# Re-ordering the dense FFN's first and last steps across the PE, ACT and DVE queues, with the final hidden transpose evacuated in two chunk halves

A Trainium2 kernel in raw Bass, reviewed for correctness before it was run.

## The reference

~~~python
import jax, jax.numpy as jnp
from jax import lax
import numpy as np
D_MODEL = 1024
BATCH = 1
SEQ = 256
DEPTH = 2
N_MIXERS = 2
N_RET_LAYERS = (DEPTH + 1) // 2
N_CONV_LAYERS = DEPTH // 2
RET_HEADS = D_MODEL // 256
RET_QK_DIM = D_MODEL // RET_HEADS
RET_V_DIM = 2 * D_MODEL // RET_HEADS
RET_CHUNK = 128
ROPE_BASE = 10000.0
CONV_WIDTH = 31
FF_DIM = 7 * D_MODEL // 2
N_EXPERTS = 8
TOP_K = 2
EPS = 1e-6
kernel_name = "hybrid_retention_conformer_moe"
def rmsnorm(x, g):
    xf = x.astype(jnp.float32)
    y = xf * lax.rsqrt(jnp.mean(xf * xf, axis=-1, keepdims=True) + EPS) * g.astype(jnp.float32)
    return y.astype(x.dtype)
def rope(t, positions):
    half = t.shape[-1] // 2
    inv = ROPE_BASE ** (-jnp.arange(half, dtype=jnp.float32) / half)
    ang = positions.astype(jnp.float32)[..., None] * inv
    c = jnp.cos(ang)[:, :, None, :]
    s = jnp.sin(ang)[:, :, None, :]
    t1, t2 = t[..., :half], t[..., half:]
    return jnp.concatenate([t1 * c - t2 * s, t2 * c + t1 * s], axis=-1)
def chunkwise_retention(q, k, v):
    B, S, H, _ = q.shape
    C = RET_CHUNK
    N = S // C
    log_gamma = jnp.log1p(-(2.0 ** (-5.0 - jnp.arange(H, dtype=jnp.float32))))
    idx = jnp.arange(C, dtype=jnp.float32)
    rel = idx[:, None] - idx[None, :]
    decay = jnp.where(rel[None] >= 0,
                      jnp.exp(jnp.maximum(rel, 0.0)[None] * log_gamma[:, None, None]), 0.0)
    xi = jnp.exp((idx + 1.0)[None, :] * log_gamma[:, None])
    zeta = jnp.exp((C - 1.0 - idx)[None, :] * log_gamma[:, None])
    gamma_c = jnp.exp(C * log_gamma)
    def to_chunks(t):
        return t.reshape(B, N, C, H, t.shape[-1]).transpose(1, 0, 3, 2, 4)
    def step(state, inp):
        qc, kc, vc = inp
        scores = jnp.einsum('bhcd,bhmd->bhcm', qc, kc) * decay[None]
        intra = jnp.einsum('bhcm,bhmv->bhcv', scores, vc)
        cross = jnp.einsum('bhcd,bhdv->bhcv', qc, state) * xi[None, :, :, None]
        new_state = state * gamma_c[None, :, None, None] + jnp.einsum(
            'bhmd,bhmv->bhdv', kc * zeta[None, :, :, None], vc)
        return new_state, intra + cross
    state0 = jnp.zeros((B, H, q.shape[-1], v.shape[-1]), jnp.float32)
    _, out = lax.scan(step, state0, (to_chunks(q), to_chunks(k), to_chunks(v)))
    return out.transpose(1, 0, 3, 2, 4).reshape(B, S, H, v.shape[-1])
def retention_mixer(h, positions, w_in, w_out):
    B, S, _ = h.shape
    proj = h @ w_in
    qk_w = RET_HEADS * RET_QK_DIM
    v_w = RET_HEADS * RET_V_DIM
    q = proj[..., :qk_w]
    k = proj[..., qk_w:2 * qk_w]
    v = proj[..., 2 * qk_w:2 * qk_w + v_w]
    g = proj[..., 2 * qk_w + v_w:]
    q = rope(q.reshape(B, S, RET_HEADS, RET_QK_DIM).astype(jnp.float32), positions)
    k = rope(k.reshape(B, S, RET_HEADS, RET_QK_DIM).astype(jnp.float32), positions) * (RET_QK_DIM ** -0.5)
    v = v.reshape(B, S, RET_HEADS, RET_V_DIM).astype(jnp.float32)
    o = chunkwise_retention(q, k, v)
    mu = jnp.mean(o, axis=-1, keepdims=True)
    var = jnp.mean(jnp.square(o - mu), axis=-1, keepdims=True)
    o = ((o - mu) * lax.rsqrt(var + EPS)).reshape(B, S, v_w).astype(h.dtype)
    return (jax.nn.silu(g) * o) @ w_out
def conv_module(h, w_pw1, b_pw1, w_dw, b_dw, ln_g, ln_b, w_pw2, b_pw2):
    a = h @ w_pw1 + b_pw1
    u = a[..., :D_MODEL] * jax.nn.sigmoid(a[..., D_MODEL:])
    u = lax.conv_general_dilated(
        u, w_dw[:, None, :], window_strides=(1,), padding=[(CONV_WIDTH - 1, 0)],
        dimension_numbers=('NWC', 'WIO', 'NWC'), feature_group_count=D_MODEL) + b_dw
    uf = u.astype(jnp.float32)
    mu = jnp.mean(uf, axis=-1, keepdims=True)
    var = jnp.mean(jnp.square(uf - mu), axis=-1, keepdims=True)
    un = ((uf - mu) * lax.rsqrt(var + EPS) * ln_g.astype(jnp.float32) + ln_b.astype(jnp.float32)).astype(h.dtype)
    return jax.nn.silu(un) @ w_pw2 + b_pw2
def swiglu(h, w_gu, w_down):
    gu = h @ w_gu
    return (jax.nn.silu(gu[..., :FF_DIM]) * gu[..., FF_DIM:]) @ w_down
def moe_swiglu(h, w_router, w_gu, w_down):
    logits = (h @ w_router).astype(jnp.float32)
    top_vals, top_idx = lax.top_k(logits, TOP_K)
    gates = jax.nn.softmax(top_vals, axis=-1)
    comb = jnp.sum(jax.nn.one_hot(top_idx, N_EXPERTS, dtype=jnp.float32) * gates[..., None],
                   axis=-2).astype(h.dtype)
    y = jnp.zeros_like(h)
    for e in range(N_EXPERTS):
        y = y + comb[..., e:e + 1] * swiglu(h, w_gu[e], w_down[e])
    return y
def setup_inputs(seed: int = 0) -> dict:
    key = jax.random.key(seed)
    ks = jax.random.split(key, 20)
    f32 = jnp.float32
    D, F, E = D_MODEL, FF_DIM, N_EXPERTS
    ret_in = 2 * RET_HEADS * RET_QK_DIM + 2 * RET_HEADS * RET_V_DIM
    ret_v = RET_HEADS * RET_V_DIM
    def nrm(k, shape, fan_in):
        return jax.random.normal(k, shape, f32) * (fan_in ** -0.5)
    def gain(k, shape):
        return 1.0 + 0.02 * jax.random.normal(k, shape, f32)
    def bias(k, shape):
        return 0.02 * jax.random.normal(k, shape, f32)
    return {
        "x": jax.random.normal(ks[0], (BATCH, SEQ, D), f32),
        "positions": jnp.broadcast_to(jnp.arange(SEQ, dtype=jnp.int32)[None, :], (BATCH, SEQ)),
        "norm_mix_g": gain(ks[1], (DEPTH, D)),
        "norm_ffn_g": gain(ks[2], (DEPTH, D)),
        "final_norm_g": gain(ks[3], (D,)),
        "ret_w_in": nrm(ks[4], (N_RET_LAYERS, D, ret_in), D),
        "ret_w_out": nrm(ks[5], (N_RET_LAYERS, ret_v, D), ret_v),
        "conv_w_pw1": nrm(ks[6], (N_CONV_LAYERS, D, 2 * D), D),
        "conv_b_pw1": bias(ks[7], (N_CONV_LAYERS, 2 * D)),
        "conv_w_dw": nrm(ks[8], (N_CONV_LAYERS, CONV_WIDTH, D), CONV_WIDTH),
        "conv_b_dw": bias(ks[9], (N_CONV_LAYERS, D)),
        "conv_ln_g": gain(ks[10], (N_CONV_LAYERS, D)),
        "conv_ln_b": bias(ks[11], (N_CONV_LAYERS, D)),
        "conv_w_pw2": nrm(ks[12], (N_CONV_LAYERS, D, D), D),
        "conv_b_pw2": bias(ks[13], (N_CONV_LAYERS, D)),
        "ffn_w_gu": nrm(ks[14], (N_RET_LAYERS, D, 2 * F), D),
        "ffn_w_down": nrm(ks[15], (N_RET_LAYERS, F, D), F),
        "moe_w_router": nrm(ks[16], (N_CONV_LAYERS, D, E), D),
        "moe_w_gu": nrm(ks[17], (N_CONV_LAYERS, E, D, 2 * F), D),
        "moe_w_down": nrm(ks[18], (N_CONV_LAYERS, E, F, D), F),
    }
def reference(x, positions, norm_mix_g, norm_ffn_g, final_norm_g, ret_w_in, ret_w_out,
              conv_w_pw1, conv_b_pw1, conv_w_dw, conv_b_dw, conv_ln_g, conv_ln_b,
              conv_w_pw2, conv_b_pw2, ffn_w_gu, ffn_w_down, moe_w_router, moe_w_gu, moe_w_down):
    h = x
    for i in range(DEPTH):
        j = i // N_MIXERS
        hn = rmsnorm(h, norm_mix_g[i])
        if i % N_MIXERS == 0:
            h = h + retention_mixer(hn, positions, ret_w_in[j], ret_w_out[j])
        else:
            h = h + conv_module(hn, conv_w_pw1[j], conv_b_pw1[j], conv_w_dw[j], conv_b_dw[j],
                                conv_ln_g[j], conv_ln_b[j], conv_w_pw2[j], conv_b_pw2[j])
        hn = rmsnorm(h, norm_ffn_g[i])
        if i % 2 == 0:
            h = h + swiglu(hn, ffn_w_gu[j], ffn_w_down[j])
        else:
            h = h + moe_swiglu(hn, moe_w_router[j], moe_w_gu[j], moe_w_down[j])
    return rmsnorm(h, final_norm_g)
_drawn_inputs = setup_inputs
def setup_inputs(seed=0):
    import zlib
    import numpy as np
    out = dict(_drawn_inputs(seed))
    spreads = {}
    factors = {'final_norm_g': 9.07,
     'conv_b_pw1': 3.942,
     'conv_ln_g': 2.844,
     'conv_ln_b': 6.661,
     'conv_b_pw2': 4.827}
    for name, (base, spread) in spreads.items():
        noise = np.random.default_rng([zlib.crc32(name.encode()), seed]).standard_normal(out[name].shape)
        drawn = base * np.exp(spread * noise) if base else spread * noise
        out[name] = __import__('jax').numpy.asarray(drawn.astype(out[name].dtype))
    for name, factor in factors.items():
        out[name] = (out[name] * factor).astype(out[name].dtype)
    return out
~~~

## The kernel before

This version passed the check below.

Parts that the change does not touch are left out, as marked.

~~~python
import numpy as np
import concourse.bass as bass
from concourse import mybir
from contextlib import ExitStack
SEQ, D, P = 256, 1024, 128
TILES = SEQ // P
HEADS, DQK, DV = 4, 256, 512
FF, NE = 3584, 8
TAPS = 31
EPS = 1e-6
BANK = 512
DC = D // P
RAW, SPLIT = 6, 3
BLK = 2048
STEPS = FF // BANK
STEP_BLOCKS = 6
B_OUT = 2 * (6 * D // BANK)
B_FFN = B_OUT + 2 * D // 256
B_PW1 = B_FFN + STEPS * STEP_BLOCKS
B_PW2 = B_PW1 + 8
B_MOE = B_PW2 + 4
PAD = TAPS - 1
PHASE = (PAD + SEQ) // 2
FULL, HALF_FULL = 1, 2
FEW, WIDE = 3, 4
MOE_BLOCKS = STEPS * STEP_BLOCKS
HALF = P // 2
VECTOR_CHUNKS = 4
GROUPS = 2 * (DC - VECTOR_CHUNKS)
EARLY_GROUPS = 5
SHIFTS = (TAPS + 1) // 2
QUARTER = D // 4
SOLO, MAINS, SIDE = 3, 4, 7
B_MAIN = B_MOE + SOLO * MOE_BLOCKS
S_MAIN = STEPS + SOLO * STEPS
MIXED = 8
ROUND = STEPS + 2
def trunk(nc, x, positions, norm_mix_g, norm_ffn_g, final_norm_g, ret_w_in, ret_w_out, conv_w_pw1,
# ... lines 39 to 41 left out
    ALU, ACT, AX = mybir.AluOpType, mybir.ActivationFunctionType, mybir.AxisListType
    ctx = ExitStack()
    with ctx:
# ... lines 45 to 92 left out
        S = at("S", [P, 2, 384], f32, r_at + 8192)
# ... lines 94 to 151 left out
        z_rows = nc.dram_tensor("z_rows", (SEQ + 1, D), f32, kind="Internal").ap()
        table = nc.dram_tensor("slot_table", (2 * NE * P, 1), f32, kind="Internal").ap()
# ... lines 154 to 176 left out
        X = [xx[:, :, 0, :], xx[:, :, 1, :], xb0, xb1]
        bank = [ctx.enter_context(nc.psum_tensor(f"bank{i}", [P, BANK], f32)) for i in range(8)]
        def sem(name):
            return ctx.enter_context(nc.semaphore(name))
# ... lines 181 to 186 left out
        L = {n: sem(f"ld_{n}") for n in ("x0", "x1", "pos", "gain0", "gain1", "gain2", "gain3", "gain4", "mats", "ident",
                                         "freq", "decay", "small", "wdw", "bias2", "wr", "route")}
        ss_done = sem("ss_done")
        ms_done = sem("ms_done")
        rstd_done = sem("rstd_done")
        mhalf_set = sem("mhalf_set")
        one_set = sem("one_set")
        gain_ps = sem("gain_ps")
        z_done = sem("z_done")
        zT_done = sem("zT_done")
        xh_done = sem("xh_done")
        xl_done = sem("xl_done")
        ang_done = sem("ang_done")
        trig_done = sem("trig_done")
        acc_free = sem("acc_free")
        half_down = sem("half_down")
        qkT_done = sem("qkT_done")
        qTc = sem("qTc")
        kTc = sem("kTc")
        s_ps = sem("s_ps")
        s_sb = sem("s_sb")
        o_ps = sem("o_ps")
        o_free = sem("o_free")
        gr_var = sem("gr_var")
        gr_rstd = sem("gr_rstd")
        gated = sem("gated")
        oT_ps = sem("oT_ps")
        oTh_done = sem("oTh_done")
        oTl_done = sem("oTl_done")
        res_done = sem("res_done")
        silu_done = sem("silu_done")
        hid_done = sem("hid_done")
        hT_ps = sem("hT_ps")
        hTh_done = sem("hTh_done")
        hTl_done = sem("hTl_done")
        small_ps = sem("small_ps")
        small_sb = sem("small_sb")
        sig_done = sem("sig_done")
        u_done = sem("u_done")
        early_mats = sem("early_mats")
        late_mats = sem("late_mats")
        phases_done = sem("phases_done")
        tap_done = sem("tap_done")
        tap_seq = sem("tap_seq")
        y_pe = sem("y_pe")
        pad_set = sem("pad_set")
        y_done = sem("y_done")
        mu_ps = sem("mu_ps")
        yc_done = sem("yc_done")
        sq_done = sem("sq_done")
        var_ps = sem("var_ps")
        var_sb = sem("var_sb")
        lnr_done = sem("lnr_done")
        lnd_done = sem("lnd_done")
        lnb_ps = sem("lnb_ps")
        yn_done = sem("yn_done")
        vh_done = sem("vh_done")
        vl_done = sem("vl_done")
        identr_done = sem("identr_done")
        hT32_done = sem("hT32_done")
        hT32b_done = sem("hT32b_done")
        lg_ps = sem("lg_ps")
        lg_max = sem("lg_max")
        ex_done = sem("ex_done")
        sel_done = sem("sel_done")
        rank_ps = sem("rank_ps")
        plan_done = sem("plan_done")
        moe_set = sem("moe_set")
        gather2_ps = sem("gather2_ps")
# ... lines 256 to 308 left out
        QKT = [6, 7, 0, 1, 2, 3, 4, 5]
        OB = [0, 2, 0, 0]
        DOWN_R = [[bank[2], bank[3]], [bank[4], bank[5]]]
        DOWN = [[bank[4], bank[5]], [bank[6], bank[7]]]
# ... lines 313 to 316 left out
        SCAT = bank[4:8]
        SCAT_MAIN = [bank[1], bank[4], bank[3], bank[5]]
        ROWS_MAIN = [bank[0], bank[2]]
        SCAT_LAST = [bank[0], bank[2], bank[4], bank[5]]
        SIDE_BANKS = [bank[1], bank[3]]
        SIDE_DOWN = [[bank[6], bank[7]], [bank[1], bank[3]]]
        SCAT_SIDE = [bank[6], bank[7], bank[1], bank[3]]
        SIDE_ROWS = [b[:, :].rearrange("p (c t n) -> p c t n", c=2, t=2) for b in SCAT_SIDE]
        FIRST_RING = [(B_MOE + i) % RAW for i in range(RAW)] + [RAW + i for i in range(len(spare))]
# ... lines 326 to 343 left out
        PARTS = 3
# ... lines 345 to 364 left out
        def _(sp):
# ... lines 366 to 381 left out
            def cols(w, half, col):
                return w[half * 512:(half + 1) * 512, bass.ds(col, BANK)].rearrange("(c p) n -> p c n", p=P)
            def rows(w, row):
                return w[bass.ds(row, 256), :].rearrange("(c p) n -> p c n", p=P)
            for n in range(12):
# ... lines 387 to 425 left out
            def solo(x, e):
                wg, wd = expert(moe_w_gu, x), expert(moe_w_down, x)
                gu(wg, B_MOE, 0, STEPS * e)
                def step(i):
                    gu(wg, B_MOE + 4, i + 1, STEPS * e + i)
                    down(wd, B_MOE + 8, i, STEPS * e + i)
# ... lines 432 to 600 left out
        def _(act):
# ... lines 602 to 698 left out
            squares(1)
            act.dma_start(gains[:, 1, :], norm_ffn_g[1].partition_broadcast(P)).then_inc(L["gain3"], 16)
            def silu(s, before, tiles, scaled=False):
                act.wait_ge(pe_done, before)
                if s is not None:
                    act.wait_ge(hid_done, 2 * s)
                for t in range(tiles):
                    if scaled:
                        act.wait_ge(rstd_done, 4)
                        last = nc.scalar.activation(sgate[:, t, :], bank[t][:, :], ACT.Silu, scale=rstd[:, t:t + 1])
                    else:
                        last = nc.scalar.activation(sgate[:, t, :], bank[t][:, :], ACT.Silu)
                last.then_inc(silu_done, 2)
            def hTh_evac(s, tiles):
                act.wait_ge(hT_ps, 2 * s)
                for t in range(tiles):
                    last = nc.scalar.activation(hTh[:, :, t, :],
                                                bank[2 + t][:, :].rearrange("p (c n) -> p c n", c=4), ACT.Copy)
                last.then_inc(hTh_done, 1)
            def step(base, s, six):
                hi(base, six)
                hi(base + 1, six)
                hTh_evac(s, TILES)
                hi(base + 2, six)
                hi(base + 3, six)
                hi(base + 4, six)
                silu(s, base + 2 + 6 * six, TILES, True)
                hi(base + 5, six)
            hi(B_FFN + 2)
            hi(B_FFN + 3)
            hi(B_FFN + 4)
            silu(None, B_FFN + 2, TILES, True)
            hi(B_FFN + 5)
            hTh_evac(1, TILES)
            hi(B_FFN + 6)
            hi(B_FFN + 7)
            hi(B_FFN + 8)
            silu(1, B_FFN + 6, TILES, True)
            hi(B_FFN + 9)
            with act.Fori(0, STEPS - 2) as i:
                step(B_FFN + 10, i + 2, i)
            hi(B_PW1 - 2)
            hTh_evac(STEPS, TILES)
            hi(B_PW1 - 1)
            hi(B_PW1)
            squares(2)
            hi(B_PW1 + 1)
            xh_evac(2)
            act.dma_start(wr[:, :, :], moe_w_router[0].rearrange("(c p) e -> p c e", p=P)).then_inc(L["wr"], 16)
            act.dma_start(route[:, :], c_route.partition_broadcast(P)).then_inc(L["route"], 16)
            def gate_sigmoid(q):
                act.wait_ge(pe_done, B_PW1 + 2 * q + 2)
                for m in range(2):
                    c = 2 * q + m
                    nc.scalar.activation(sig(c), bank[pw1_bank(q) + 2 + m][:, 0:SEQ], ACT.Sigmoid,
                                         bias=smallT[:, 4 * DC + c:4 * DC + c + 1]).then_inc(sig_done, 1)
            def group_mat(g, shares=(0, TAPS + 1)):
                for j in range(*shares):
                    last = nc.scalar.activation(group_mats[g][:, j * HALF:(j + 1) * HALF], fold[:, 0:HALF], ACT.Copy,
                                                scale=group_taps[:, g, j:j + 1])
                if shares[1] == TAPS + 1:
                    last.then_inc(late_mats, 1)
            def split_phases(c):
                act.wait_ge(u_done, c + 1)
                act.wait_ge(pad_set, GROUPS + 1)
                for h in range(2):
                    g = 2 * (c - VECTOR_CHUNKS) + h
                    for r in range(2):
                        last = nc.scalar.activation(phases[g][r * HALF:(r + 1) * HALF, PAD // 2:PHASE],
                                                    y[h * HALF:(h + 1) * HALF, c, r:SEQ:2], ACT.Copy)
                last.then_inc(phases_done, 1)
            def tap_out(c):
                act.wait_ge(tap_done, 2 * (c - VECTOR_CHUNKS) + 2)
                for h in range(2):
                    g = 2 * (c - VECTOR_CHUNKS) + h
                    for part in range(2):
                        lanes = slice(part * HALF, (part + 1) * HALF)
                        last = nc.scalar.activation(y[h * HALF:(h + 1) * HALF, c, 1 - part:SEQ:2],
# ... lines 777 to 897 left out
            def gate_out(s, before):
                act.wait_ge(pe_done, before)
                act.wait_ge(hid_done, 2 * s)
                act.wait_ge(hT_ps, 2 * s)
                nc.scalar.activation(gate_in, bank[0][:, :], ACT.Copy).then_inc(silu_done, 1)
            def up_out(before):
                act.wait_ge(pe_done, before)
                nc.scalar.activation(up_in, bank[2][:, :], ACT.Copy).then_inc(hid_done, 1)
            def gate_silu(s):
                act.wait_ge(hT_ps, 2 * s + 1)
                nc.scalar.activation(gateT, bank[0][:, 0:2 * P].rearrange("p (c n) -> p c n", c=4),
                                     ACT.Silu).then_inc(silu_done, 1)
            def hidT_hi(s):
                act.wait_ge(hid_done, 2 * s)
                nc.scalar.activation(hT[:, :, 0, HALF:P], hidT, ACT.Copy).then_inc(hTh_done, 1)
            def few_front(e):
                six, done = STEPS * e, STEPS * e + STEPS
# ... lines 915 to 951 left out
            def hidden_hi(s, kind):
                if kind == FEW:
                    act.wait_ge(hid_done, hids(s))
                    nc.scalar.activation(hT[:, :, 0, HALF:P], hidT, ACT.Copy).then_inc(hTh_done, 1)
                else:
                    hTh_evac(s, 1)
            def gates(s, before, kind):
                act.wait_ge(pe_done, before)
                act.wait_ge(hid_done, hids(s))
                if kind == FEW:
                    act.wait_ge(hT_ps, 2 * s)
                    nc.scalar.activation(gate_in, bank[0][:, :], ACT.Copy).then_inc(silu_done, 1)
                else:
                    nc.scalar.activation(sgate[:, 0, :], bank[0][:, :], ACT.Silu).then_inc(silu_done, 3)
            def ups(s, before, kind):
                if kind == FEW:
                    up_out(before)
                    act.wait_ge(hT_ps, 2 * s + 1)
                    nc.scalar.activation(gate_sum, halves_of(bank[0])[0], ACT.Copy).then_inc(silu_done, 1)
            def ups_folded(s, before, kind):
                if kind == FEW:
                    up_out(before)
                    act.wait_ge(hT_ps, 2 * s + 1)
                    nc.scalar.activation(gateT, bank[0][:, 0:2 * P].rearrange("p (c n) -> p c n", c=4),
                                         ACT.Silu).then_inc(silu_done, 2)
            def turned(s, kind):
                if kind == FEW:
                    act.wait_ge(hid_done, hids(s) + 2)
                    nc.scalar.activation(gateT, gate_sum, ACT.Silu).then_inc(silu_done, 1)
                    act.wait_ge(hT_ps, 2 * s + 2)
                    nc.scalar.activation(up_sum, halves_of(bank[2])[0], ACT.Copy).then_inc(hid_done, 1)
            def mixed_steps(i, w, kind):
# ... lines 984 to 1146 left out
        def _(dve):
# ... lines 1148 to 1152 left out
            def lo(base, six=0):
# ... lines 1154 to 1157 left out
                nc.vector.tensor_tensor(wlo[base % SPLIT][:, :], ring[home(base, six)][:, :],
                                        whi[base % SPLIT][:, :].bitcast(f32), ALU.subtract).then_inc(lo_done, 1)
            def mean_square(k, t):
                dve.wait_ge(ss_done, 2 * k + t + 1)
# ... lines 1162 to 1175 left out
            def xl_evac(k, tiles=range(TILES)):
                for t in tiles:
                    for q in range(2):
                        dve.wait_ge(xh_done, 4 * k + 2 * t + q + 1)
                        nc.vector.tensor_tensor(xl[:, 4 * q:4 * q + 4, t, :],
                                                bank[2 * t + q][:, :].rearrange("p (c n) -> p c n", c=4),
                                                xh[:, 4 * q:4 * q + 4, t, :].bitcast(f32),
                                                ALU.subtract).then_inc(xl_done, 1)
            def normalise_first(t):
                dve.wait_ge(gain_ps, 1)
# ... lines 1186 to 1204 left out
            MAGIC = 12582912.0
# ... lines 1206 to 1213 left out
            PI = 3.1415925
# ... lines 1215 to 1256 left out
            def head(h):
# ... lines 1258 to 1266 left out
                for t in range(TILES):
                    m = 2 * h + t
                    nc.vector.scalar_tensor_tensor(o[:, h, t, :], bank[OB[h] + t][:, :], mv[:, m, 0:1], sg[:, h, t, :],
                                                   ALU.subtract, ALU.mult).then_inc(o_free, 1)
            def oTl_evac(h):
                for t in range(TILES):
                    dve.wait_ge(oTh_done, 2 * h + t + 1)
                    nc.vector.tensor_tensor(oTl[:, 4 * h:4 * h + 4, t * P:(t + 1) * P],
                                            bank[6 + t][:, :].rearrange("p (c n) -> p c n", c=4),
                                            oTh[:, 4 * h:4 * h + 4, t * P:(t + 1) * P].bitcast(f32),
                                            ALU.subtract).then_inc(oTl_done, 1)
            decayed(0)
            decayed(1)
# ... lines 1280 to 1333 left out
            def hidden_scaled(s, used):
                dve.wait_ge(pe_done, used)
                dve.wait_ge(silu_done, 2 * s + 2)
                for t in range(TILES):
                    last = nc.vector.scalar_tensor_tensor(hid[:, t, :], bank[2 + t][:, :], rstd[:, t:t + 1], sgate[:, t, :],
                                                          ALU.mult, ALU.mult)
                last.then_inc(hid_done, 2)
            def hidden(s, used, tiles):
                dve.wait_ge(pe_done, used)
                dve.wait_ge(silu_done, 2 * s + 2)
                for t in range(tiles):
                    last = nc.vector.tensor_tensor(hid[:, t, :], bank[2 + t][:, :], sgate[:, t, :], ALU.mult)
                last.then_inc(hid_done, 2)
            def hTl_evac(s, tiles):
                dve.wait_ge(hTh_done, s)
                for t in range(tiles):
                    last = nc.vector.tensor_tensor(hTl[:, :, t, :], bank[2 + t][:, :].rearrange("p (c n) -> p c n", c=4),
                                                   hTh[:, :, t, :].bitcast(f32), ALU.subtract)
                last.then_inc(hTl_done, 1)
            def step(base, s, six):
                lo(base, six)
                lo(base + 1, six)
# ... lines 1356 to 1359 left out
            def vl(c):
                dve.wait_ge(vh_done, c + 1)
                nc.vector.tensor_tensor(xl[:, c, :, :], y[:, c, :].rearrange("p (t n) -> p t n", t=TILES),
                                        xh[:, c, :, :].bitcast(f32), ALU.subtract).then_inc(vl_done, 1)
            for b in range(2, 6):
                lo(B_FFN + b)
                if b == 4:
                    hidden_scaled(0, B_FFN + 4)
            def group_tables():
                for h in range(2):
                    of = slice(h * HALF, (h + 1) * HALF)
                    for r in range(2):
                        lanes = slice(r * HALF, (r + 1) * HALF)
                        nc.vector.tensor_copy(
                            group_taps[lanes, h:GROUPS:2, 1 - r:TAPS + 1 - r],
                            wdwT[of, :].rearrange("p (k c) -> p c k", c=DC)[:, VECTOR_CHUNKS:DC, :])
                        nc.vector.tensor_copy(group_bias[lanes, h:GROUPS:2], smallT[of, VECTOR_CHUNKS:DC])
                nc.vector.memset(group_taps[0:HALF, :, 0:1], 0.0)
                own(nc.vector.memset(group_taps[HALF:P, :, TAPS:TAPS + 1], 0.0))
            def early_mat(g):
                nc.vector.tensor_tensor(group_mats[g][:, :].rearrange("p (j n) -> p j n", n=HALF),
                                        fold[:, 0:HALF].unsqueeze(1).to_broadcast([P, TAPS + 1, HALF]),
                                        group_taps[:, g, :].unsqueeze(2).to_broadcast([P, TAPS + 1, HALF]),
                                        ALU.mult).then_inc(early_mats, 1)
            dve.wait_ge(pe_done, B_FFN)
            group_tables()
            early_mat(0)
            hTl_evac(1, TILES)
            for b in range(6, 10):
                lo(B_FFN + b)
                early_mat(b - 5)
            hidden_scaled(1, B_FFN + 8)
            with dve.Fori(0, STEPS - 2) as i:
                step(B_FFN + 10, i + 2, i)
            lo(B_PW1 - 2)
            hTl_evac(STEPS, TILES)
            lo(B_PW1 - 1)
            lo(B_PW1)
            residual(2, B_PW1)
            xl_evac(2)
            for b in range(1, 4):
                lo(B_PW1 + b)
            dve.wait_ge(small_sb, 2)
            dve.wait_ge(pad_set, 1)
            def glu(q):
                for m in range(2):
                    c = 2 * q + m
                    dve.wait_ge(sig_done, c + 1)
                    u = uT[:, c, PAD:PAD + SEQ] if c < VECTOR_CHUNKS else y[:, c, :]
                    nc.vector.scalar_tensor_tensor(u, bank[pw1_bank(q) + m][:, 0:SEQ],
                                                   smallT[:, 3 * DC + c:3 * DC + c + 1], sig(c),
                                                   ALU.add, ALU.mult).then_inc(u_done, 1)
            done = [0] * VECTOR_CHUNKS
            count = [0]
            def tap(c, k):
                if k:
                    dve.wait_ge(tap_seq, done[c])
                else:
                    dve.wait_ge(u_done, c + 1)
                w = wdwT[:, k * DC + c:k * DC + c + 1]
                if k == 0:
                    ins = nc.vector.tensor_scalar(y[:, c, :], uT[:, c, 0:SEQ], w, smallT[:, c:c + 1], ALU.mult, ALU.add)
                else:
                    ins = nc.vector.scalar_tensor_tensor(y[:, c, :], uT[:, c, k:k + SEQ], w, y[:, c, :], ALU.mult, ALU.add)
                ins.then_inc(tap_seq, 1)
                count[0] += 1
                done[c] = count[0]
            glu(0)
            lo(B_PW1 + 4)
            for k in range(7):
                if k == 4:
# ... lines 1431 to 1464 left out
            for c in range(DC):
                nc.vector.tensor_tensor(y[:, c, :], y[:, c, :], bank[0][:, 0:SEQ], ALU.subtract).then_inc(yc_done, 1)
            dve.wait_ge(var_ps, 1)
            for t in range(TILES):
# ... lines 1469 to 1556 left out
            def xl_gathered(e, banks=bank):
                for q in range(2):
                    dve.wait_ge(xeh_done, 2 * e + q + 1)
                    nc.vector.tensor_tensor(xl[:, 4 * q:4 * q + 4, 0, :], banks[q][:, :].rearrange("p (c n) -> p c n", c=4),
                                                   xh[:, 4 * q:4 * q + 4, 0, :].bitcast(f32), ALU.subtract).then_inc(xel_done, 1)
            xl_gathered(0)
            lo(B_MOE + 2)
# ... lines 1564 to 1572 left out
            own(nc.vector.tensor_tensor(perm[:, :, :], planf[:, 5, :].unsqueeze(1).to_broadcast([P, NE, NE]),
                                        route[:, 72:72 + NE].unsqueeze(2).to_broadcast([P, NE, NE]), ALU.is_equal))
            def in_order(dst, src, rows):
                picked = w64[:, :, :, :].rearrange("p i t (a b) -> p (i t) a b", a=NE)[:, 0:rows]
                own(nc.vector.tensor_tensor(picked, src.unsqueeze(2).to_broadcast([P, rows, NE, NE]),
# ... lines 1578 to 1597 left out
            def y_lo(e):
                for n in range(2):
                    dve.wait_ge(yh_done, 2 * e + n + 1)
                    cols = slice(n * BANK, (n + 1) * BANK)
                    nc.vector.tensor_tensor(yl[:, 0, cols], DOWN[0][n][:, :], yh[:, 0, cols].bitcast(f32),
                                            ALU.subtract).then_inc(yl_done, 1)
            def y_lo2(n2):
                dve.wait_ge(y2h_done, n2 + 1)
# ... lines 1606 to 1645 left out
            def hidT_product(s):
                dve.wait_ge(hT_ps, 2 * s + 2)
                dve.wait_ge(silu_done, 2 * s + 2)
                nc.vector.tensor_tensor(hidT, bank[2][:, 0:2 * P].rearrange("p (c n) -> p c n", c=4), gateT,
                                        ALU.mult).then_inc(hid_done, 1)
            def hidT_lo(s):
                dve.wait_ge(hTh_done, s)
                nc.vector.tensor_tensor(hT[:, :, 0, P:P + HALF], hidT, hT[:, :, 0, HALF:P].bitcast(f32),
                                        ALU.subtract).then_inc(hTl_done, 1)
            def few_front(e):
                six, done = STEPS * e, STEPS * e + STEPS
# ... lines 1657 to 1679 left out
            def gate_fold(s, kind):
                if kind == FEW:
                    dve.wait_ge(silu_done, silus(s) + 2)
                    nc.vector.tensor_tensor(gate_sum, halves_of(bank[0])[1], gate_sum, ALU.add).then_inc(hid_done, 1)
            def up_fold(s, kind):
# ... lines 1685 to 1687 left out
            def main_product(s, kind):
                if kind == FEW:
                    dve.wait_ge(silu_done, silus(s) + 3)
                    dve.wait_ge(hid_done, hids(s) + 4)
                    nc.vector.tensor_tensor(hidT, up_sum, gateT, ALU.mult).then_inc(hid_done, 1)
            def folded_product(s, kind):
                if kind == FEW:
                    dve.wait_ge(hT_ps, 2 * s + 2)
                    dve.wait_ge(silu_done, silus(s) + 3)
                    nc.vector.tensor_tensor(hidT, bank[2][:, 0:2 * P].rearrange("p (c n) -> p c n", c=4), gateT,
# ... lines 1698 to 1910 left out
            for n in range(2):
                dve.wait_ge(yh_done, 2 * NE + n + 1)
                cols = slice(n * BANK, (n + 1) * BANK)
                nc.vector.tensor_tensor(last_yl[:, cols], DOWN[0][n][:, :], last_yh[:, cols].bitcast(f32),
                                        ALU.subtract).then_inc(yl_done, 1)
            accumulate(SIDE, SCAT_SIDE, NE, (1,))
            dve.wait_ge(res_done, 2 * SIDE + 8)
# ... lines 1918 to 1926 left out
        def _(pe):
# ... lines 1928 to 1936 left out
            def columns_lo(base, dst, half, t, kind):
# ... lines 1938 to 1941 left out
                return last
            def columns(base, acc, half, ready=None, tiles=TILES, six=0):
                pe.wait_ge(hi_done, base + 1 + 6 * six)
                for t in range(tiles):
# ... lines 1946 to 1953 left out
                last.then_inc(pe_done, 1)
            def rows(base, ah, al, first_chunk, start, stop, six=0, banks=DOWN):
                pe.wait_ge(hi_done, base + 1 + 6 * six)
                slot_ = base % SPLIT
# ... lines 1958 to 1992 left out
            def expert_ups(base, half, need, six):
# ... lines 1994 to 1996 left out
                with pe.Else():
# ... lines 1998 to 2002 left out
                    block_columns(base, bank[2], half, 0, FULL, six, final=True).then_inc(pe_done, 1)
            def rows_hi(base, first_chunk, t, kind, down=DOWN, start=False, hid_T=hT):
                for c in range(2):
                    kc = first_chunk + c
# ... lines 2007 to 2013 left out
                return last
            def rows_lo(base, first_chunk, stop, t, kind, down=DOWN, hid_T=hT):
                for c in range(2):
                    kc = first_chunk + c
# ... lines 2018 to 2021 left out
                return last
            def block_rows(base, first_chunk, stop, t, kind, six, down=DOWN, start=False, hid_T=hT, final=False):
                last = rows_hi(base, first_chunk, t, kind, down, start, hid_T)
                if final:
# ... lines 2026 to 2148 left out
            def chunk_turn(t, kind, banks=bank[2:4], of=hid):
# ... lines 2150 to 2155 left out
                return last
            def hT_turn(s):
                pe.wait_ge(hid_done, 2 * s + 2)
                chunk_turn(0, FULL)
                chunk_turn(1, FULL).then_inc(hT_ps, 2)
            def few_turn(dst, src, how):
                for c in range(4):
                    last = nc.tensor.matmul(dst[:, c * HALF:(c + 1) * HALF], src[:, c * P:(c + 1) * P], how[:, 0:HALF],
                                            start=True, stop=True)
                last.then_inc(hT_ps, 1)
            def gate_turn(s, how, need):
                with pe.If(need < 1):
                    pe.wait_ge(silu_done, 2 * s + 1)
                    few_turn(bank[0], gate_in, how)
            def expert_turn(s, need):
                with pe.If(need < 1):
                    pe.wait_ge(hid_done, 2 * s + 1)
                    few_turn(bank[2], up_in, fold)
                with pe.Else():
                    pe.wait_ge(hid_done, 2 * s + 2)
                    with pe.If(need > 1):
                        with pe.If(need > 2):
                            chunk_turn(1, FULL)
                        with pe.Else():
                            chunk_turn(1, HALF_FULL)
                    chunk_turn(0, FULL).then_inc(hT_ps, 2)
            def ups_free(s, need):
                with pe.If(need < 1):
                    pe.wait_ge(hid_done, 2 * s)
                with pe.Else():
                    pe.wait_ge(hTl_done, s)
            def step(base, s, first=False, six=0):
                pe.wait_ge(silu_done, 2 * s)
                columns(base, bank[0:2], 0, six=six)
                columns(base + 1, bank[0:2], 1, six=six)
                pe.wait_ge(hTl_done, s)
                columns(base + 2, bank[2:4], 0, six=six)
                columns(base + 3, bank[2:4], 1, six=six)
                rows(base + 4, hTh, hTl, 0, first, False, six)
                rows(base + 5, hTh, hTl, 2, False, False, six)
                hT_turn(s)
            turn(1)
            pe.wait_ge(xl_done, 6)
            for half in range(2):
                columns(B_FFN + half, bank[0:2], half, 4)
            for half in range(2):
                columns(B_FFN + 2 + half, bank[2:4], half)
            hT_turn(0)
            pe.wait_ge(res_done, 2)
            step(B_FFN + 4, 1, True)
            with pe.Fori(0, STEPS - 2) as i:
                step(B_FFN + 10, i + 2, six=i)
            pe.wait_ge(hTl_done, STEPS)
            rows(B_PW1 - 2, hTh, hTl, 0, False, False)
            rows(B_PW1 - 1, hTh, hTl, 2, False, True)
            turn(2)
            def channels(q, half):
                base = B_PW1 + 2 * q + half
                acc = [bank[pw1_bank(q) + m][:, 0:SEQ].rearrange("p (t n) -> p t n", t=TILES) for m in range(4)]
                pe.wait_ge(hi_done, base + 1)
                if base == B_PW1:
                    pe.wait_ge(xh_done, 12)
                for m in range(4):
                    for c in range(4):
                        kc, wh = 4 * half + c, whi[base % SPLIT][:, c * BANK + m * P:c * BANK + (m + 1) * P]
                        nc.tensor.matmul(acc[m], wh, xh[:, kc, :, :], start=kc == 0, stop=False)
                if base == B_PW1:
                    pe.wait_ge(xl_done, 12)
                for m in range(4):
                    for c in range(4):
                        kc, wh = 4 * half + c, whi[base % SPLIT][:, c * BANK + m * P:c * BANK + (m + 1) * P]
                        last = nc.tensor.matmul(acc[m], wh, xl[:, kc, :, :], start=False, stop=False)
                last.then_inc(whi_read, 1)
                pe.wait_ge(lo_done, base + 1)
                for m in range(4):
                    for c in range(4):
                        kc, wl = 4 * half + c, wlo[base % SPLIT][:, c * BANK + m * P:c * BANK + (m + 1) * P]
                        last = nc.tensor.matmul(acc[m], wl, xh[:, kc, :, :], start=False, stop=kc == DC - 1)
                last.then_inc(pe_done, 1)
            for q in range(4):
                if q >= 2:
                    pe.wait_ge(u_done, 2 * q - 2)
                for half in range(2):
                    channels(q, half)
            def mean_sum(c, first, last):
                return nc.tensor.matmul(bank[0][:, 0:SEQ], share, y[:, c, :], start=first, stop=last)
            for g in range(GROUPS):
# ... lines 2243 to 2389 left out
            def expert(e, need):
# ... lines 2391 to 2401 left out
                with pe.If(need > 1):
                    pe.wait_ge(xel2_done, wide_before(pe, e) + 1)
                    gates_first(1, six).then_inc(pe_done, 2)
                pe.wait_ge(hTl_done, done)
                expert_ups(B_MOE + 2, 0, need, six)
                expert_ups(B_MOE + 3, 1, need, six)
# ... lines 2408 to 2420 left out
                with pe.Fori(0, STEPS - 1) as i:
                    pe.wait_ge(silu_done, 2 * (done + 1 + i))
                    expert_gates(B_MOE + 4, 0, need, six + i)
                    expert_gates(B_MOE + 5, 1, need, six + i)
# ... lines 2425 to 2427 left out
                    gate_turn(done + 1 + i, fold, need)
                    pe.wait_ge(hTl_done, done + 1 + i)
                    expert_rows(B_MOE + 8, 0, False, need, six + i)
                    expert_rows(B_MOE + 9, 2, False, need, six + i)
                    expert_turn(done + 1 + i, need)
                pe.wait_ge(silu_done, 2 * (done + STEPS))
                pe.wait_ge(order_done, 1)
                pe.wait_ge(rows_in, 16 * e + 16)
                turn_rows(0, bank[0:2], gather_ps).then_inc(gather_ps, 1)
                pe.wait_ge(hTl_done, done + STEPS)
                expert_rows(B_MOE + 40, 0, False, need, six)
                expert_rows(B_MOE + 41, 2, True, need, six)
# ... lines 2440 to 2449 left out
            def plain_turn(dst, src):
                for c in range(4):
                    last = nc.tensor.transpose(dst[:, c * P:(c + 1) * P], src[:, c * P:(c + 1) * P], ident)
                last.then_inc(hT_ps, 1)
            def main_ups_free(s, need):
                with pe.If(need < 1):
                    pe.wait_ge(hid_done, hids(s))
                with pe.Else():
                    pe.wait_ge(hTl_done, s)
            def main_columns(base, dst, half, need, six):
                pe.wait_ge(hi_done, base + 1 + 6 * six)
# ... lines 2461 to 2467 left out
            def main_ups(base, s, need, six, folded=True):
                main_columns(base + 2, bank[2], 0, need, six)
                main_columns(base + 3, bank[2], 1, need, six)
                with pe.If(need < 1):
                    pe.wait_ge(silu_done, silus(s) + 1)
                    if folded:
                        few_turn(bank[0], gate_in, fold)
# ... lines 2475 to 2482 left out
            def main_turn(s, need, folded=True):
# ... lines 2484 to 2489 left out
                with pe.Else():
                    pe.wait_ge(hid_done, hids(s) + 5)
                    chunk_turn(0, FULL).then_inc(hT_ps, 2)
            def main_step(base, s, need, six):
                pe.wait_ge(silu_done, silus(s))
                main_gates(base, need, six)
                main_ups_free(s, need)
                main_ups(base, s, need, six)
                pe.wait_ge(hTl_done, s)
                main_rows(base + 4, 0, False, need, six)
                main_rows(base + 5, 2, False, need, six)
# ... lines 2501 to 2657 left out
INPUTS = ["x", "positions", "norm_mix_g", "norm_ffn_g", "final_norm_g", "ret_w_in", "ret_w_out", "conv_w_pw1",
          "conv_b_pw1", "conv_w_dw", "conv_b_dw", "conv_ln_g", "conv_ln_b", "conv_w_pw2", "conv_b_pw2", "ffn_w_gu",
          "ffn_w_down", "moe_w_router", "moe_w_gu", "moe_w_down"]
def kernel(**inputs):
# ... lines 2662 to 2665 left out
    for name, a in [(n, inputs[n]) for n in INPUTS] + list(constants().items()):
        a = np.ascontiguousarray(a)
        arrays[f"in_{name}"] = a
        args.append(nc.dram_tensor(f"in_{name}", a.shape, mybir.dt.from_np(a.dtype), kind="ExternalInput").ap())
    args.append(nc.dram_tensor("out_h", (1, SEQ, D), mybir.dt.float32, kind="ExternalOutput").ap())
# ... lines 2671 to 2674 left out
~~~

## The change

The change hides the hidden-transpose latency at both ends of the dense SwiGLU loop. At the start, a block of step 1's gate matmuls runs before the first transpose. At the end, the last loop trip is unrolled so that the transpose is issued between the two down-projection blocks of step 5. The last hidden tile is then evacuated in chunk pairs, signalled by `hTh_half` and `hTl_half`, so block `B_PW1 - 2` can start while chunks 2 and 3 are still being split.

~~~diff
--- before.py
+++ after.py
@@ -218,8 +218,10 @@
         hid_done = sem("hid_done")
         hT_ps = sem("hT_ps")
         hTh_done = sem("hTh_done")
         hTl_done = sem("hTl_done")
+        hTh_half = sem("hTh_half")
+        hTl_half = sem("hTl_half")
         small_ps = sem("small_ps")
         small_sb = sem("small_sb")
         sig_done = sem("sig_done")
         u_done = sem("u_done")
@@ -728,19 +730,28 @@
             hi(B_FFN + 3)
             hi(B_FFN + 4)
             silu(None, B_FFN + 2, TILES, True)
             hi(B_FFN + 5)
+            hi(B_FFN + 6)
             hTh_evac(1, TILES)
-            hi(B_FFN + 6)
             hi(B_FFN + 7)
             hi(B_FFN + 8)
             silu(1, B_FFN + 6, TILES, True)
             hi(B_FFN + 9)
             with act.Fori(0, STEPS - 2) as i:
                 step(B_FFN + 10, i + 2, i)
+            def hTh_chunks(half, signal):
+                for t in range(TILES):
+                    last = nc.scalar.activation(hT[:, 2 * half:2 * half + 2, t, 0:P],
+                                                bank[2 + t][:, half * SEQ:(half + 1) * SEQ].rearrange("p (c n) -> p c n", c=2),
+                                                ACT.Copy)
+                last.then_inc(signal, 1)
             hi(B_PW1 - 2)
-            hTh_evac(STEPS, TILES)
+            act.wait_ge(hT_ps, 2 * STEPS)
+            hTh_chunks(0, hTh_half)
             hi(B_PW1 - 1)
+            act.wait_ge(pe_done, B_PW1 - 2)
+            hTh_chunks(1, hTh_done)
             hi(B_PW1)
             squares(2)
             hi(B_PW1 + 1)
             xh_evac(2)
@@ -1390,11 +1401,20 @@
                 early_mat(b - 5)
             hidden_scaled(1, B_FFN + 8)
             with dve.Fori(0, STEPS - 2) as i:
                 step(B_FFN + 10, i + 2, i)
+            def hTl_chunks(half, signal):
+                for t in range(TILES):
+                    last = nc.vector.tensor_tensor(hT[:, 2 * half:2 * half + 2, t, P:2 * P],
+                                                   bank[2 + t][:, half * SEQ:(half + 1) * SEQ].rearrange("p (c n) -> p c n", c=2),
+                                                   hT[:, 2 * half:2 * half + 2, t, 0:P].bitcast(f32), ALU.subtract)
+                last.then_inc(signal, 1)
             lo(B_PW1 - 2)
-            hTl_evac(STEPS, TILES)
+            dve.wait_ge(hTh_half, 1)
+            hTl_chunks(0, hTl_half)
             lo(B_PW1 - 1)
+            dve.wait_ge(hTh_done, STEPS)
+            hTl_chunks(1, hTl_done)
             lo(B_PW1)
             residual(2, B_PW1)
             xl_evac(2)
             for b in range(1, 4):
@@ -2199,15 +2219,34 @@
             for half in range(2):
                 columns(B_FFN + half, bank[0:2], half, 4)
             for half in range(2):
                 columns(B_FFN + 2 + half, bank[2:4], half)
+            pe.wait_ge(silu_done, 2)
+            columns(B_FFN + 4, bank[0:2], 0)
             hT_turn(0)
+            columns(B_FFN + 5, bank[0:2], 1)
+            pe.wait_ge(hTl_done, 1)
+            for half in range(2):
+                columns(B_FFN + 6 + half, bank[2:4], half)
             pe.wait_ge(res_done, 2)
-            step(B_FFN + 4, 1, True)
-            with pe.Fori(0, STEPS - 2) as i:
+            rows(B_FFN + 8, hTh, hTl, 0, True, False)
+            rows(B_FFN + 9, hTh, hTl, 2, False, False)
+            hT_turn(1)
+            with pe.Fori(0, STEPS - 3) as i:
                 step(B_FFN + 10, i + 2, six=i)
+            base = B_PW1 - 8
+            pe.wait_ge(silu_done, 2 * (STEPS - 1))
+            for half in range(2):
+                columns(base + half, bank[0:2], half)
+            pe.wait_ge(hTl_done, STEPS - 1)
+            for half in range(2):
+                columns(base + 2 + half, bank[2:4], half)
+            rows(base + 4, hTh, hTl, 0, False, False)
+            hT_turn(STEPS - 1)
+            rows(base + 5, hTh, hTl, 2, False, False)
+            pe.wait_ge(hTl_half, 1)
+            rows(B_PW1 - 2, hTh, hTl, 0, False, False)
             pe.wait_ge(hTl_done, STEPS)
-            rows(B_PW1 - 2, hTh, hTl, 0, False, False)
             rows(B_PW1 - 1, hTh, hTl, 2, False, True)
             turn(2)
             def channels(q, half):
                 base = B_PW1 + 2 * q + half
~~~

## The check

The check is the build for the chip, then a run in the instruction-level simulator with its race detector on. The run must end, and the outputs must be finite and agree with the reference within bounds. The ways it can end:

A. it passes
B. a data race: two accesses to the same memory (SBUF, PSUM or DRAM) that nothing orders, a PSUM bank conflict among them
C. a semaphore race: a wait that different increments can meet, or an increment or clear that is not ordered with a wait and can change what the wait sees
D. deadlock or hang: instructions wait on each other for ever, whether the build finds the cycle, the simulator stops, or the run times out
E. NaN or inf turns up in an output or on the way
F. wrong values: finite, but they differ from the reference by more than the check allows
G. a read of memory that was never written or still holds another tile's data, or an access out of bounds
H. the build refuses the kernel: no space, an operand or instruction that the hardware rules do not allow, or a check of the builder such as low-precision accumulation
I. the chip stops the program with an error

## The review, before the run

Numbers used: STEPS = 7, B_FFN = 32, B_PW1 = 74. The unrolled PE trip covers blocks 66 to 71, and the tail is blocks 72 and 73.

**Block order and counts.** The PE loop now runs 4 trips (blocks 42 to 65, s = 2..5). `base = B_PW1 - 8` gives 66, where the fifth trip began, and 66 % SPLIT is 0 as before. Blocks still retire in index order, so `pe_done`, `hi_done` and `lo_done` keep their meaning. `silu_done` 12 and `hTl_done` 6 match the old s = 6 waits. Safe.

**Start of the FFN.** `pe.wait_ge(silu_done, 2)` protects banks 0 and 1 before block 36. `hT_turn(0)` writes only banks 2 and 3 between two halves of an accumulation in banks 0 and 1, so no written-bits are cleared. ACT's earlier `hi(B_FFN + 6)` needs only the slot of block 35, which PE finishes before `hT_turn(0)`. No cycle.

**Deadlock at the end.** `hT_turn(6)` needs `hid_done` 14. The DVE product behind it needs blocks up to 69, `silu_done` 14 and probably `lo(71)`. That needs `hi(71)` and the slot of block 68, not PE block 71. `hi(73)` needs the slot of block 70, read before the turn. The chain closes.

**SBUF reuse of hT.** `hTh_chunks(0, …)` overwrites chunks 0 and 1 after `hT_ps` 14. That follows `rows(base + 4, …)` in PE order, so block 70's reads are finished. Chunks 2 and 3 wait for `act.wait_ge(pe_done, B_PW1 - 2)`, which is 72 and means block 71 is done. DVE inherits both orders through `hTh_half` and `hTh_done`. PE then reads chunks 0 and 1 while chunks 2 and 3 are written; these are disjoint bytes. `hTh_done` and `hTl_done` still reach 7.

**Shapes and numerics.** `half * SEQ:(half + 1) * SEQ` is 256 columns, two chunks of 128, matching `2 * half:2 * half + 2`. The hi part at 0:P and the lo part at P:2P agree with `hidT_lo`. The arithmetic is unchanged.

**PSUM banks 2 and 3: least trusted.** Each bank holds one token tile with all four chunks, so a chunk half is half of both banks rather than one bank.

After ACT signals `hTh_half`, DVE's `hTl_chunks(0, hTl_half)` reads columns 0:256 of banks 2 and 3. ACT's `hTh_chunks(1, hTh_done)` reads columns 256:512 of the same banks and all the same partitions.

ACT's waits before that read are those of `hi(B_PW1 - 1)` and `pe_done` 72. By slot arithmetic the first concerns block 70, although the body of `hi` is not shown. The second ends at block 71, which PE finishes before `pe.wait_ge(hTl_half, 1)`. Neither implies that DVE has finished `hTl_chunks(0)`. ACT never waits on `hTl_half`, and DVE's `lo(B_PW1 - 1)` comes after the read.

The Trainium skill's page "PSUM — Partial Sum Buffer" says two engines in one bank and quadrant at once collide even when both only read, and even at disjoint columns. The old code was safe: `hTh_evac` finished both banks before `hTl_evac` touched either. The other visible hi/lo evacuations also hand over whole banks, for example `xl_evac` and `y_lo`.

In likely timing DVE's short read falls under ACT's 2048-element `hi(73)`, so the streams may not meet. A detector that asks for an ordering edge would still report the pair. One that ignores read-read pairs, or judges by simulated time, would let it pass.

PE writes to banks 2 and 3 are safe: `turn(2)` follows `hTl_done` 7, and between the turns PE writes only banks 4 to 7.

**Build.** Two more semaphores are added; the total is not fully visible.

Chances: A 0.39, B 0.52, C 0.02, D 0.03, E 0.005, F 0.015, G 0.005, H 0.01, I 0.005.

Forecast: B

## The result

The version failed with a data race.

~~~text
PsumBankConflict: PSUM bank conflict (core 0): Activation READ(bank2) and the earlier DVE READ(bank2) both use PSUM bank 2, partitions 0-31, and nothing orders them: the earlier instruction is DVE instruction #227 and engine Activation is only synchronized with DVE instructions through #225. Two engines may not access one 2048-byte PSUM bank within the same 32-partition quadrant at the same time, reads included and whether or not their bytes overlap (here partitions 0-127 on DVE and 0-127 on Activation): the bank is one single-ported RAM per partition and the hardware does not arbitrate. On trn2 the NEFF runs to completion and NRT reports TRAINIUM_NC_ERROR_TYPE_PSUM_COLLISION (NRT_EXEC_COMPLETED_WITH_ERR, code 1004), a colliding read can return corrupted data and a colliding Activation or DVE write is mostly dropped; measured for every pairing of a PE write, an Activation read or write and a DVE read or write in one block, clean across quadrants and across banks. Order the two with a semaphore wait, or put them on different banks. (neuron-cc's scheduler fences such pairs, in a pass concourse does not run; Tile serializes the accesses to each PSUM bank.)
Prior Instruction I-4951 : DVE TensorTensor wait:S[hTh_half]>=1 out=[dt.float32r@hT_96_set+128:[[2048, 128], [512, 2], [1, 128]]] in=[dt.float32@bank2_set:[[512, 128], [1, 256]], dt.float32@hT_96_set:[[2048, 128], [512, 2], [1, 128]]] op=AluOpType.subtract 
Current Instruction I-1823 : ACT Activation wait:S[pe_done]>=72 out=[dt.float32r@hT_96_set+1024:[[2048, 128], [512, 2], [1, 128]]] in=[dt.float32@bank2_set+256:[[512, 128], [1, 256]], 0, 1, 0] func=ActivationFunctionType.Copy 
~~~

## The repair

A later version passed the same check. Against the failing version:

~~~diff
--- before.py
+++ after.py
@@ -744,18 +744,19 @@
                     last = nc.scalar.activation(hT[:, 2 * half:2 * half + 2, t, 0:P],
                                                 bank[2 + t][:, half * SEQ:(half + 1) * SEQ].rearrange("p (c n) -> p c n", c=2),
                                                 ACT.Copy)
                 last.then_inc(signal, 1)
             hi(B_PW1 - 2)
             act.wait_ge(hT_ps, 2 * STEPS)
             hTh_chunks(0, hTh_half)
             hi(B_PW1 - 1)
             act.wait_ge(pe_done, B_PW1 - 2)
+            act.wait_ge(hTl_half, 1)
             hTh_chunks(1, hTh_done)
             hi(B_PW1)
             squares(2)
             hi(B_PW1 + 1)
             xh_evac(2)
             act.dma_start(wr[:, :, :], moe_w_router[0].rearrange("(c p) e -> p c e", p=P)).then_inc(L["wr"], 16)
             act.dma_start(route[:, :], c_route.partition_broadcast(P)).then_inc(L["route"], 16)
             def gate_sigmoid(q):
                 act.wait_ge(pe_done, B_PW1 + 2 * q + 2)
~~~

## Why

**The two accesses.** The tool's later instruction is an Activation that waits `S[pe_done]>=72` and reads `bank2_set+256`. `B_PW1` is 74, so this is the t = 0 copy of `hTh_chunks(1, hTh_done)` behind `act.wait_ge(pe_done, B_PW1 - 2)`.

The earlier one is a DVE TensorTensor that waits `S[hTh_half]>=1` and reads `bank2_set` from column 0. That is the t = 0 subtraction of `hTl_chunks(0, hTl_half)`.

**Why they share a bank.** A bank row is 512 fp32 values, 2048 bytes. `bank[2 + t][:, half * SEQ:(half + 1) * SEQ]` gives DVE columns 0 to 255 and ACT columns 256 to 511, on partitions 0 to 127 in both cases. The bytes differ, but the bank and all four quadrants are the same. The loop splits each bank by chunk, so a half signal hands over half of banks 2 and 3 and never a whole bank.

The SBUF side is not at fault. DVE writes at `hT_96_set+128`, the lo part of chunks 0 and 1. ACT writes at `+1024`, the hi part from chunk 2 on.

**Why nothing orders them.** In ACT's queue the order is `hTh_chunks(0, hTh_half)`, `hi(B_PW1 - 1)`, the `pe_done` wait, then `hTh_chunks(1, hTh_done)`. In DVE's queue it is `lo(B_PW1 - 2)`, `dve.wait_ge(hTh_half, 1)`, then `hTl_chunks(0, hTl_half)`.

The edge from `hTh_half` runs only from ACT to DVE. The way back would be `hTl_half`, and in the failing version only PE waits on it. `pe_done` 72 marks the end of PE block 71, which PE issues before its own `pe.wait_ge(hTl_half, 1)`. It therefore says nothing about DVE's chunk read.

The message agrees: the DVE read is #227, and ACT is synchronized with DVE only through #225. Which instruction #225 is, the text does not say.

Before the change, `hTh_evac(STEPS, TILES)` read both banks whole and signalled once. `hTl_evac` started only after that, so ACT had no second read of that tile to collide.

**The repair.** It is one line, `act.wait_ge(hTl_half, 1)`, placed before `hTh_chunks(1, hTh_done)`. `hTl_half` is raised by the t = 1 subtraction, the last of DVE's in-order pair, so the wait covers DVE's reads of both bank 2 and bank 3. The rest was already ordered: DVE's second pair waits for `hTh_done` to reach STEPS.

The banks now pass ACT, DVE, ACT, DVE in turn. This is a real ordering edge and not a silenced check. It closes no cycle: DVE's first pair needs `hTh_half` and `lo(B_PW1 - 2)`, whose counterparts ACT issues earlier, and the repaired version passed.

The `pe_done` wait stays, for another purpose: it protects chunks 2 and 3 of `hT` from PE's reads in block 71. The moved `hi(B_FFN + 6)`, the PE re-ordering at both ends and the shorter `pe.Fori` are not in the repair; the repaired version passed with them unchanged.

**Not settled.** The message reports a missing order. It does not show that the two reads overlapped in simulated time. What the extra wait costs in time is not shown.

## On a chip

It could do harm: the skill page "PSUM — Partial Sum Buffer" records that an ACT read and a DVE read in one bank and quadrant at the same time raise `PSUM_COLLISION` (status 1004) and mostly return wrong data, even at disjoint columns. Here that could corrupt the hi half of chunks 2 and 3 or the lo half of chunks 0 and 1 of the last hidden tile. Whether the two reads would in fact coincide on a chip is not shown.

## The review in hindsight

The forecast was right and named the exact pair. The deciding step was to work out that "a chunk half is half of both banks rather than one bank" and then to look for an edge from DVE back to ACT: "ACT never waits on `hTl_half`, and DVE's `lo(B_PW1 - 1)` comes after the read." It also saw that `pe_done` 72 belongs to a block PE finishes before its own wait on `hTl_half`, which rules out an indirect edge through that wait.

One weakness is the 0.39 kept for a pass, on the ground that the detector might ignore read-read pairs or judge by simulated time. The page the review cites counts reads against reads as collisions. The timing argument, that DVE's read falls under `hi(73)`, was an estimate and no ordering.

## What to carry to other kernels

When an evacuation by two engines is cut into halves so that they pipeline, check whether the cut follows PSUM bank boundaries. If both halves lie in one bank and quadrant, the first engine's second read and the second engine's first read must be ordered one way or the other (here by a wait of the first engine on the second), even though both only read and at disjoint columns. For every new handover semaphore, list who waits on it: a signal from ACT to DVE orders nothing from DVE back to ACT, and a wait on a third engine's counter helps only if that count is itself ordered after the access in question.
